# A change to a kernel

A Trainium2 kernel in raw Bass. Each change is traced through the code before it is run; then its result is given, and at the end why.

## The inputs

From the reference program:

~~~python
D_MODEL = 1024
BATCH = 1
SEQ = 256
DEPTH = 2
HEAD_DIM = 64
D_FF = 2816
MACARON_WEIGHT = 0.5
NORM_EPS = 1e-6
QBLK = 128
GATHER_QBLK = 16
NEG_INF = -1e30
FORCE_SCORE = 1e9
REL_BUCKETS = 32
REL_MAX_DIST = 1024
A_SLOT = 0
C_SLOT = 8
D_SLOT = 16
REL_SLOTS = 24
A_HEADS = 8
A_KV_HEADS = 2
A_WINDOW = 128
B_HEADS = 8
MLA_Q_RANK = 256
MLA_KV_RANK = 128
MLA_NOPE = 64
MLA_ROPE = 32
MLA_V = 64
ROPE_THETA = 10000.0
C_HEADS = 8
C_KV_HEADS = 2
CMP_BLOCK = 32
CMP_STRIDE = 16
CMP_HIDDEN = 256
SEL_BLOCK = 64
SEL_TOPK = 8
NSA_WINDOW = 256
D_HEADS = 8
MOBA_BLOCK = 256
MOBA_TOPK = 3
AB_COLS = (A_HEADS * HEAD_DIM, A_KV_HEADS * HEAD_DIM, A_KV_HEADS * HEAD_DIM, MLA_Q_RANK, MLA_KV_RANK, MLA_ROPE)
CD_COLS = (C_HEADS * HEAD_DIM,) + (C_KV_HEADS * HEAD_DIM,) * 6 + (3 * C_HEADS,) + (D_HEADS * HEAD_DIM,) * 3
AB_OUT = A_HEADS * HEAD_DIM + B_HEADS * MLA_V
CD_OUT = C_HEADS * HEAD_DIM + D_HEADS * HEAD_DIM
kernel_name = 'hybrid_swa_mla_nsa_moba_macaron'
def setup_inputs(seed: int = 0) -> dict:
    key = jax.random.key(seed)
    keys = iter(jax.random.split(key, 64))
    def normal(shape, scale):
        return scale * jax.random.normal(next(keys), shape, jnp.float32)
    def dense(fan_in, fan_out):
        return normal((fan_in, fan_out), fan_in ** -0.5)
    def gain(n):
        return 1.0 + normal((n,), 0.05)
    def add_ffn(d, prefix):
        d[prefix + '_pre'] = gain(D_MODEL)
        d[prefix + '_post'] = gain(D_MODEL)
        d[prefix + '_wg'] = dense(D_MODEL, D_FF)
        d[prefix + '_wu'] = dense(D_MODEL, D_FF)
        d[prefix + '_wd'] = dense(D_FF, D_MODEL)
    d = {}
    d['x'] = normal((BATCH, SEQ, D_MODEL), 1.0)
    d['rel_bias_table'] = normal((REL_BUCKETS, REL_SLOTS), 0.3)
    add_ffn(d, 'l0_ffn1')
    d['l0_mix_pre'] = gain(D_MODEL)
    d['l0_mix_post'] = gain(D_MODEL)
    d['l0_w_in'] = dense(D_MODEL, sum(AB_COLS))
    d['l0_sinks'] = normal((A_HEADS,), 0.5)
    d['l0_mla_q_norm'] = gain(MLA_Q_RANK)
    d['l0_mla_w_uq'] = dense(MLA_Q_RANK, B_HEADS * (MLA_NOPE + MLA_ROPE))
    d['l0_mla_kv_norm'] = gain(MLA_KV_RANK)
    d['l0_mla_w_ukv'] = dense(MLA_KV_RANK, B_HEADS * (MLA_NOPE + MLA_V))
    d['l0_w_out'] = dense(AB_OUT, D_MODEL)
    add_ffn(d, 'l0_ffn2')
    add_ffn(d, 'l1_ffn1')
    d['l1_mix_pre'] = gain(D_MODEL)
    d['l1_mix_post'] = gain(D_MODEL)
    d['l1_w_in'] = dense(D_MODEL, sum(CD_COLS))
    d['l1_nsa_pe_k'] = normal((CMP_BLOCK, HEAD_DIM), 0.3)
    d['l1_nsa_pe_v'] = normal((CMP_BLOCK, HEAD_DIM), 0.3)
    d['l1_nsa_wk1'] = dense(CMP_BLOCK * HEAD_DIM, CMP_HIDDEN)
    d['l1_nsa_wk2'] = dense(CMP_HIDDEN, HEAD_DIM)
    d['l1_nsa_wv1'] = dense(CMP_BLOCK * HEAD_DIM, CMP_HIDDEN)
    d['l1_nsa_wv2'] = dense(CMP_HIDDEN, HEAD_DIM)
    d['l1_w_out'] = dense(CD_OUT, D_MODEL)
    add_ffn(d, 'l1_ffn2')
    return d
def setup_inputs(seed=0):
    import zlib
    import numpy as np
    out = dict(_drawn_inputs(seed))
    spreads = {}
    factors = {'l0_sinks': 7.022,
     'l0_ffn2_post': 3.419,
     'l1_ffn1_post': 3.712,
     'l1_nsa_pe_k': 5.097,
     'l1_ffn2_pre': 2.966,
     'l1_ffn2_post': 4.397,
     'l1_mix_post': 3.24}
    for name, (base, spread) in spreads.items():
        noise = np.random.default_rng([zlib.crc32(name.encode()), seed]).standard_normal(out[name].shape)
        drawn = base * np.exp(spread * noise) if base else spread * noise
        out[name] = jnp.asarray(drawn.astype(out[name].dtype))
    for name, factor in factors.items():
        out[name] = (out[name] * factor).astype(out[name].dtype)
    return out
~~~

## The kernel

This version passes the check below. Parts that the changes do not touch are left out, as marked.

~~~python
import math
from contextlib import ExitStack
import numpy as np
import concourse.bass as bass
from concourse import mybir
F32 = mybir.dt.float32
F32R = mybir.dt.float32r
ALU = mybir.AluOpType
ACT = mybir.ActivationFunctionType
AX = mybir.AxisListType.X
P = 128
SEQ = 256
TILES = SEQ // P
D = 1024
KD = D // P
# ... lines 16 to 38 left out
MAIN = KD * 512
# ... lines 40 to 44 left out
def buckets():
    n = np.arange(SEQ)
    nf = np.maximum(n, 1).astype(np.float32)
    exact = BUCKETS // 2
    large = exact + (np.log(nf / np.float32(exact)) / np.float32(math.log(MAX_DIST / exact))
                     * np.float32(BUCKETS - exact)).astype(np.int32)
    return np.where(n < exact, n, np.minimum(large, BUCKETS - 1))
def trunk(nc, a, out):
    n_mix0 = len(MIX0_BLOCKS) + 3
    n_mix1 = len(MIX1_BLOCKS) + 2
    counts = {"l0_mix": n_mix0, "l1_mix": n_mix1}
    first_block, n = {}, 0
    for s in STAGES:
        first_block[s] = n
        n += counts.get(s, FBLOCKS)
    total_blocks = n
    def main_dmas(n):
        for s in STAGES:
            if s in FFNS and first_block[s] <= n < first_block[s] + FBLOCKS:
                return 0 if n < len(FIRST_PIECES) else 2
# ... lines 65 to 72 stand in the diff
    def first_count(n, i):
        if i in WITH_MAIN[n]:
            return True, 2 * n + WITH_MAIN[n].index(i) + 1
        return False, sum(len(sizes) - 2 for sizes in FIRST_PIECES[:n]) + sum(j not in WITH_MAIN[n] for j in range(i)) + 1
    job_counts = [("ka", 1), ("lat", 3), ("qa", 2), ("kvk", 1), ("ks", 1), ("kvv", 1), ("qc", 2),
                  ("kw", 1), ("qd", 2), ("kd", 2)]
    job_base, n = {}, 0
    for name, k in job_counts:
        job_base[name] = n
        n += k
    XT_GROUPS = ((0,), (1, 2), (3, 4), (5, 6, 7))
    TURNS = {name: i for i, name in enumerate(("norm1", "out0", "norm2", "norm3", "norm4", "out1", "norm5"))}
    proj_base = {"w_in0": 0, "w_in1": 2 * len(MIX0_BLOCKS)}
    rstd_base, n = {}, 0
    for name, k in [("pre0", 2), ("post0", 2), ("pre1", 2), ("lat", 4), ("post1", 2), ("pre2", 2), ("post2", 2),
                    ("pre3", 2), ("post3", 2), ("pre4", 2), ("post4", 2), ("pre5", 2), ("post5", 2)]:
        rstd_base[name] = n
        n += k
    n_rstd = n
    ss_of, n = {}, 0
# ... lines 93 to 102 left out
    with ExitStack() as ctx:
        def sb(name, shape, dt=F32):
            return ctx.enter_context(nc.sbuf_tensor(name, shape, dt))
        def sem(name):
            return ctx.enter_context(nc.semaphore(name))
# ... lines 108 to 120 left out
        xt_hi = sb("xt_hi", [P, KD, SEQ], F32R)
# ... lines 122 to 130 left out
        heads = sb("heads", [P, 2 * DOWN])
# ... lines 132 to 164 left out
        first_gain = first_x[:, 0:KD]
        first_xt = first_x[:, KD:].rearrange("p (k t) -> p k t", k=KD)
# ... lines 167 to 195 left out
        zk = logit[:, :, :].rearrange("p a b -> p (a b)")[:, 0:480].rearrange("p (m g c) -> p m g c", m=16, g=2)
        zv = probt[:, :, :].rearrange("p a b -> p (a b)")[:, 0:480].rearrange("p (m g c) -> p m g c", m=16, g=2)
        vcmp = h[:, :, :].rearrange("p g (a d) -> p g a d", a=4)
        branch = h[:, :, :].rearrange("p t c -> p (t c)").rearrange("p (h d) -> p h d", h=HEADS)
        def bias_of_slot(slot, keys):
            first = bias[:, slot, keys - 1:keys]
            return bass.AP(tensor=first.tensor, offset=first.offset, ap=[list(first.ap[0]), [-1, keys]])
        def score_bank(u):
            return ps[:, u % 3, :]
        def turned_bank(u):
            return ps[:, 3 + u % 3, :]
        def copied_by_act(u):
            return u // UNITS != ATT["mla"] and u % HEADS in (0, 2)
        def copied(u):
            mine = copied_by_act(u)
            return (pt_by_act if mine else pt_copied), sum(copied_by_act(v) == mine for v in range(u + 1))
        def prob_slot(u):
            return logit[:, u % 6, :] if u % 6 < 3 else gpost[:, (u % 6 - 3) * SEQ:(u % 6 - 2) * SEQ]
        def probt_slot(u):
# ... lines 215 to 221 stand in the diff
        main_landed = [sem("main_landed0"), sem("main_landed1")]
        down_landed, end_landed = sem("down_landed"), sem("end_landed")
        gpost_landed = sem("gpost_landed")
        rows_stored, first_bias_landed, bias_landed = sem("rows_stored"), sem("first_bias_landed"), sem("bias_landed")
        main_hi, main_lo = sem("main_hi"), sem("main_lo")
        d_hi, d_lo = sem("d_hi"), sem("d_lo")
        end_ready, end_h, end_l = sem("end_ready"), sem("end_h"), sem("end_l")
        const_step, table_loaded = sem("const_step"), sem("table_loaded")
        ss_ready, ms_ready, rstd_ready = sem("ss_ready"), sem("ms_ready"), sem("rstd_ready")
        y_ready = sem("y_ready")
        y_scaled, x_new = sem("y_scaled"), sem("x_new")
        xt_ready, xt_h, xt_done = sem("xt_ready"), sem("xt_h"), sem("xt_done")
        t_ready, t_hi, t_done = sem("t_ready"), sem("t_hi"), sem("t_done")
        gu_ready, silu_done, h_ready = sem("gu_ready"), sem("silu_done"), sem("h_ready")
        ht_ready, ht_h, ht_l = sem("ht_ready"), sem("ht_h"), sem("ht_l")
        down_used = sem("down_used")
        rows_step = sem("rows_step")
        proj_ready, proj_out = sem("proj_ready"), sem("proj_out")
        up_ready, up_q_out, kv_out = sem("up_ready"), sem("up_q_out"), sem("kv_out")
# ... lines 241 to 266 left out
        def wait_block_used(eng, n, g=lambda c, k: c):
# ... lines 268 to 271 left out
            if s in FFNS:
                eng.wait_ge(gu_ready, g(2 * (FFNS.index(s) * FBLOCKS + m + 1), 2))
            elif s == "l0_mix":
                if m < len(MIX0_BLOCKS):
                    eng.wait_ge(proj_ready, 2 * (m + 1))
                elif m == len(MIX0_BLOCKS):
                    eng.wait_ge(up_ready, 8)
                else:
                    eng.wait_ge(y_ready, 4 + 3 + (m - len(MIX0_BLOCKS) - 1))
            elif m >= len(MIX1_BLOCKS):
                eng.wait_ge(y_ready, 16 + 3 + (m - len(MIX1_BLOCKS)))
            elif isinstance(MIX1_BLOCKS[m], str):
                eng.wait_ge(hid_ready, 1 + sum(isinstance(b, str) for b in MIX1_BLOCKS[:m]))
            else:
                eng.wait_ge(proj_ready, proj_base["w_in1"] + 2 * (1 + sum(not isinstance(b, str) for b in MIX1_BLOCKS[:m])))
# ... lines 287 to 302 left out
        def first_piece(n, i):
            lo = 512 * first_start(n, i)
            return lambda b: b[:, n, lo:lo + 512 * FIRST_PIECES[n][i]]
# ... lines 306 to 323 left out
                       job_base["kvv"]: 1}
        MLA_TURNS = [(0, 0), (1, 0), (0, 2), (1, 2), (0, 4), (1, 4), (0, 6), (1, 6)]
        MLA_BANKS = (6, 1, 7, 0, 6, 7, 6, 7)
        def mla_bank(j):
            return ps[0:MLA_K, MLA_BANKS[j], :].rearrange("p (k t) -> p k t", k=2)
        t_banks = []
        for job in range(sum(k for _, k in job_counts)):
            t_banks.append(SPARE_BANKS.get(job, 6 + sum(j not in SPARE_BANKS for j in range(job)) % 2))
        def t_bank(job):
            return ps[:, t_banks[job], 0:SEQ]
        def t_bank_four(job):
            return ps[:, t_banks[job], :].rearrange("p (k t) -> p k t", k=4)
        def stacked_q(t, par):
            rows, others = slice(64 * par, 64 * par + 64), slice(64 * (1 - par), 64 * (2 - par))
            slots = stack_q.rearrange("p (k par) c -> p par k c", par=2)[:, par, :, t * P:(t + 1) * P]
            return t_bank_four(job_base["qa"] + t)[rows, :, :], slots[rows, :, :], slots[others, :, :]
        def mixed_q(i, par):
            rows, others = slice(64 * par, 64 * par + 64), slice(64 * (1 - par), 64 * (2 - par))
            slots = mix_q.rearrange("p (i k par) c -> p i par k c", i=2, par=2)[:, i, par, :, :]
# ... lines 343 to 348 stand in the diff
            queue.dma_start(first_x[:, cols], a["first_x"][:, cols]).then_inc(first_x_landed[i], 16)
        def load_bias(queue, first, count, landed):
            src = bass.AP(tensor=rows_dram.tensor, offset=first * ROW, ap=[[1, P], [ROW, count], [1, SEQ]])
            queue.dma_start(bias[:, 0:count, :], src).then_inc(landed, 16)
        @block.sync
        def _(sp):
            def first_main(n, i):
                k, size = first_start(n, i), FIRST_PIECES[n][i]
                sp.dma_start(raw[:, n, 512 * k:512 * (k + size)], a["first_main"][:, n, 512 * k:512 * (k + size)])\
                  .then_inc(first_landed[n][i], 16)
            def load_x(t):
# ... lines 360 to 373 stand in the diff
                dst = raw[:, n % 2, :].rearrange("p (k two c) -> p k two c", two=2, c=FB)
                for i, part in enumerate(("wg", "wu")):
                    src = a[f"{w}_{part}"].rearrange("(k p) n -> p k n", p=P)[:, :, cols]
                    sp.dma_start(dst[:, :, i, :], src).then_inc(main_landed[n % 2], 16)
            def ffn_down(w, j):
                rows = a[f"{w}_wd"].rearrange("(j c p) n -> j p c n", p=P, c=FC)
                src = rows[j] if isinstance(j, int) else rows[bass.ds(j, 1)].rearrange("o p c n -> (o p) c n")
                sp.dma_start(raw_down[:, :].rearrange("p (c n) -> p c n", c=FC), src).then_inc(down_landed, 16)
            def ring_wait(n):
                if n >= 2:
                    sp.wait_ge(main_lo, 2 * (n - 1))
            def down_wait(d):
                if d >= 1:
                    sp.wait_ge(d_lo, 2 * d)
            first_blocks()
            for s_no, s in enumerate(STAGES):
                n0 = first_block[s]
                if s in FFNS:
                    d0 = FFNS.index(s) * FBLOCKS
                    for j in range(PEEL):
                        ring_wait(n0 + j)
                        if n0 + j >= len(FIRST_PIECES):
# ... lines 396 to 449 left out
        def _(pool):
# ... lines 451 to 473 left out
            def rotate(x1, x2, cos, sin, tmp):
                for i, (u, v) in enumerate(((x1, cos), (x2, sin), (x2, cos), (x1, sin))):
                    rope_op(pool.tensor_tensor(tmp[i], u, v, ALU.mult))
# ... lines 477 to 526 left out
            for r in range(n_rstd):
# ... lines 528 to 561 left out
                            rows, others = slice(64 * par, 64 * par + 64), slice(64 * (1 - par), 64 * (2 - par))
                            _, hi, _ = moba_slots(i, par)
                            pool.wait_ge(moba_hi, 5 + 2 * i + par)
                            pool.tensor_copy(hi[others, :, :], hi[rows, :, :]).then_inc(moba_doubled, 1)
                            pool.wait_ge(moba_doubled, 2 * i + par + 1)
                    add_branch(0, OUT_BEFORE["slc"])
                    add_branch(2, OUT_BEFORE["win"])
                    split_both(first_block["l1_mix"] + len(MIX1_BLOCKS) + 1)
                size = D if not lat <= r < lat + 4 else (MLA_Q if r < lat + 2 else MLA_KV)
                c = ss_of[r]
                if ss_of.get(r + 1, n_ss) == c + 2:
                    pool.wait_ge(ss_ready, c + 2)
                    pool.tensor_scalar(meansq[:, r:r + 1], sumsq[:, c:c + 1], sumsq[:, c + 1:c + 2], D * EPS, ALU.add,
                                       ALU.add).then_inc(ms_ready, 1)
                else:
                    pool.wait_ge(ss_ready, c + 1)
                    pool.tensor_scalar(meansq[:, r:r + 1], sumsq[:, c:c + 1], 1.0 / size, EPS, ALU.mult, ALU.add)\
                        .then_inc(ms_ready, 1)
                pool.wait_ge(ms_ready, r + 1)
                pool.tensor_tensor(rstd[:, r:r + 1], meansq[:, r:r + 1], half[:, :], ALU.pow).then_inc(rstd_ready, 1)
# ... lines 582 to 588 stand in the diff
                if tables[0] > 0:
                    act.wait_ge(table_loaded, tables[0])
                act.activation(spare[:, :], ident[:, 0:1], func).then_inc(table_loaded, 1)
                tables[0] += 1
            load_table(ACT.Silu)
            def load_gpost(s):
                act.dma_start(gpost[:, :], bass.AP(tensor=a[f"{s}_post"].tensor, offset=0, ap=[[0, P], [1, D]]))\
                   .then_inc(gpost_landed, 16)
            def split_main(n, g=lambda c, k: c, which=(0, 1)):
                act.wait_ge(main_landed[n % 2], g(landed_value(n), 32))
                wait_block_used(act, n - 2, g)
                for i in which:
                    part = pieces(n)[i]
                    act.activation(part(w_hi), part(raw), ACT.Copy).then_inc(main_hi, 1)
            def split_late(n):
                act.wait_ge(main_landed[n % 2], landed_value(n))
                wait_block_used(act, n - 2)
                for i in range(2):
                    part = quarter(n, i)
                    act.activation(part(w_hi), part(raw), ACT.Copy).then_inc((first_hi, main_hi)[i], 1)
                part = pieces(n)[1]
                act.activation(part(w_hi), part(raw), ACT.Copy).then_inc(main_hi, 1)
            def split_first(n, i):
                act.wait_ge(first_landed[n][i], 16)
                part = first_piece(n, i)
                act.activation(part(w_hi), part(raw), ACT.Copy).then_inc((first_hi, main_hi)[first_count(n, i)[0]], 1)
            def turned_hi(name, t, gain=None, groups=range(len(XT_GROUPS))):
                base = TURNS[name]
                for i in groups:
                    group = XT_GROUPS[i]
                    act.wait_ge(xt_ready, 8 * base + 4 * t + i + 1)
                    for k in group:
                        kw = {} if gain is None else {"scale": gcol[:, gain + k:gain + k + 1]}
                        act.activation(xt_hi[:, k, t * P:(t + 1) * P], xt_bank(name, t, k), ACT.Copy, **kw)\
                           .then_inc(xt_h, 1)
            def x_squares(s_no, t):
                r = ss_of[rstd_base[f"pre{s_no}"] + t]
# ... lines 626 to 639 stand in the diff
                    if t == 1:
                        act.wait_ge(y_scaled, 4 * s_no + part + 1)
                    r = ss_of[rstd_base[f"post{s_no}"] + t] + part
                    act.activation(ps[:, ((4, 7), (0, 1))[t][part], :], ps[:, 2 * t + part, :], ACT.Square,
                                   accum_out=sumsq[:, r:r + 1]).then_inc(ss_ready, 1)
            def join(s_no, meanwhile):
                if STAGES[s_no] not in FFNS:
                    load_table(ACT.Silu)
                    act.wait_ge(xt_done, 16 * TURNS["out0" if s_no == 1 else "out1"] + 16)
                if s_no == 0:
                    act.wait_ge(small_landed, 16)
                y_squares(s_no, 0)
                more = s_no + 1 < len(STAGES)
                if STAGES[s_no] in FFNS:
                    meanwhile()
                if more:
                    turned_hi(f"norm{s_no + 1}", 0, gain=8 * (s_no + 1))
                if STAGES[s_no] not in FFNS:
                    meanwhile()
# ... lines 659 to 666 left out
            def ffn(u, s_no):
# ... lines 668 to 688 left out
                def down_rows(jc, part, g):
                    if isinstance(jc, int) and jc == FBLOCKS - 1:
                        act.wait_ge(end_landed, 16 * (u + 1))
                        act.activation(down_part(end_hi, part), down_part(raw_end, part), ACT.Copy).then_inc(d_hi, 1)
                        return
                    if part == 0:
                        act.wait_ge(down_landed, g(16 * (u * (FBLOCKS - 1) + jc + 1), 16))
                    act.activation(down_part(down_hi, part), down_part(raw_down, part), ACT.Copy).then_inc(d_hi, 1)
                def behind(jc, g):
                    turned_h(jc, g)
                    for part in range(2):
                        down_rows(jc, part, g)
                def step(jc, g, which=(0, 1)):
                    if jc >= 1:
                        behind(jc - 1, g)
                    silu(jc, 0, g)
                    split_main(n0 + jc + 1, g, which)
                    silu(jc, 1, g)
                def fixed(c, k):
# ... lines 708 to 719 stand in the diff
                if u == 0:
                    first_step()
                else:
                    step(0, fixed, which=(1,))
                step(1, fixed)
                with act.Fori(0, (FBLOCKS - PEEL) // 2) as i:
                    for q in range(2):
                        step(2 + q, lambda c, k, i=i: c + (2 * k if k != 32 else 32) * i)
                behind(FBLOCKS - 2, fixed)
                silu(FBLOCKS - 1, 0, fixed)
                for part in range(2):
                    down_rows(FBLOCKS - 1, part, fixed)
                turned_end(0)
                if n0 + FBLOCKS < total_blocks:
                    split_main(n0 + FBLOCKS)
                silu(FBLOCKS - 1, 1, fixed)
                join(s_no, lambda: turned_end(1))
            def project_out(j0, s_no, copies, tiles=range(TILES)):
                for t in tiles:
# ... lines 739 to 914 left out
        def _(pe):
# ... lines 916 to 948 left out
            def product(n, t, width, bank, lo=None, chunks=None, midway={}, span=range(KD)):
                for k in span:
                    if k in midway:
                        midway[k]()
                    if chunks is not None:
                        pe.wait_ge(xt_done, 16 * TURNS[chunks] + 8 * t + k + 1)
                    late = n == first_block["l1_mix"] + 6
                    if late and k == 0:
                        pe.wait_ge(first_lo, FIRST_SPLITS + 1)
                    elif late and k == KD // 4:
                        pe.wait_ge(main_lo, 2 * n + 1)
                    elif k % (KD // 2) == 0:
                        half_no = k // (KD // 2)
                        pe.wait_ge(main_lo, (2 * n + 1 if lo is None else lo) + half_no)
                    ins = three(ps[:, bank, 0:width], xt_hi[:, k, t * P:(t + 1) * P], xt_lo[:, k, t * P:(t + 1) * P],
                                main_view(w_hi, n, k, width), main_view(w_lo, n, k, width), k == 0, k == KD - 1)
                return ins
            def first_terms(n, chunks, tiles):
                for k in chunks:
                    piece = [i for i in range(len(FIRST_PIECES[n])) if first_start(n, i) == k]
                    for i in piece:
# ... lines 970 to 976 stand in the diff
                        pe.wait_ge(first_x_lo, k + 1)
                    for t in tiles:
                        mm(ps[:, 4 + t, :], xt_lo[:, k, t * P:(t + 1) * P], main_view(w_hi, n, k, 512), False, False)
                    for i in piece:
                        with_main, count = first_count(n, i)
                        pe.wait_ge((first_lo, main_lo)[with_main], count)
                    for t in tiles:
                        ins = mm(ps[:, 4 + t, :], xt_hi[:, k, t * P:(t + 1) * P], main_view(w_lo, n, k, 512), False,
                                 k == KD - 1)
                        if k == KD - 1:
                            ins.then_inc(gu_ready, 1)
            def ffn(u, s_no):
                n0, d0 = first_block[STAGES[s_no]], u * FBLOCKS
                def gate_up(jc, g, tiles=range(TILES)):
                    n = n0 + jc
                    first = isinstance(jc, int) and jc == 0
                    for t in tiles:
                        if d0 + jc >= 1:
                            pe.wait_ge(h_ready, g(2 * (d0 + jc - 1) + t + 1, 2))
# ... lines 996 to 1014 left out
                usual, at_end = (ht_hi, ht_lo, down_hi, down_lo), (end_ht_hi, end_ht_lo, end_hi, end_lo)
                def down(jc, g, tiles=range(TILES)):
                    pe.wait_ge(ht_l, g(d0 + jc + 1, 1))
                    for part in range(2):
                        pe.wait_ge(d_lo, g(2 * (d0 + jc) + part + 1, 2))
                        for t in tiles:
                            ins = rows_product(jc, t, part, usual)
                    if TILES - 1 in tiles:
                        ins.then_inc(down_used, 1)
                def down_end(t, part):
                    pe.wait_ge(*((end_l, u + 1), (ht_l, d0 + FBLOCKS))[t])
                    pe.wait_ge(d_lo, 2 * (d0 + FBLOCKS - 1) + part + 1)
                    rows_product(FBLOCKS - 1, t, part, at_end).then_inc(y_ready, 1)
                def fixed(c, k):
                    return c
                def turn_first():
                    pe.wait_ge(h_ready, 2)
                    for t in range(TILES):
                        for c in range(FC):
                            at = c * SEQ + t * P
# ... lines 1035 to 1041 stand in the diff
                    for t in range(TILES):
                        pe.wait_ge(h_ready, t + 1)
                        first_terms(1, range(0, 4), (t,))
                    turn_first()
                    for t in range(TILES):
                        first_terms(1, range(4, 8), (t,))
                if u == 0:
                    first_blocks()
                else:
                    gate_up(0, fixed)
                    gate_up(1, fixed)
                down(0, fixed)
                gate_up(2, fixed)
                down(1, fixed)
                with pe.Fori(0, (FBLOCKS - PEEL) // 2 - 1) as i:
                    for q in range(2):
                        def looped(c, k, i=i):
                            return c + 2 * k * i
                        gate_up(PEEL + q, looped)
                        down(PEEL + q - 1, looped)
# ... lines 1062 to 1144 left out
                    if turned and n == count + LAG_T - 1:
                        pe.wait_ge(logits_ready, base + count)
                        pe.wait_ge(head_out, OUT_BEFORE[parts[-1][0]] + 1)
                        if turned == "out1":
                            pe.wait_ge(branch_added, 4)
                        turn_whole(attn, 0, turned)
                    if n >= LAG_V:
                        values(base + n - LAG_V)
            def w_out(turned, n, s_no, heads_out):
                def turn_other():
                    pe.wait_ge(xt_done, 16 * TURNS[turned] + KD)
                    pe.wait_ge(head_out, heads_out)
                    turn_whole(attn, 1, turned)
                aside = {(0, 0): {KD // 2: turn_other}, (1, 0): {KD - 2: lambda: turn_x(s_no + 1, 0)}}
                for t in range(TILES):
                    for part in range(2):
                        ins = product(n + part, t, 512, 2 * t + part, chunks=turned, midway=aside.get((t, part), {}))
                        ins.then_inc(y_ready, 1)
            def keep_busy(count):
# ... lines 1164 to 1170 stand in the diff
            project(n0 + 1, 2, 384, 2)
            def turn_k_and_latents():
                pe.wait_ge(proj_out, OUT["w_in0"][1])
                turn_pairs("ka", lambda t, k: stage[:, t, 768:768 + P], 1)
                turn_pairs("lat", lambda t, k: stage[:, t, k * P:(k + 1) * P] if k < 2 else latent[:, t, 0:P], 3)
            def turn_queries(t):
                pe.wait_ge(proj_out, OUT["w_in0"][2] - 1 + t)
                job = job_base["qa"] + t
                turn(job, [(t_bank_four(job)[:, k, :], stage[:, t, 256 + k * P:256 + (k + 1) * P]) for k in range(4)])
            project(n0 + 2, 4, 384, 0, between=turn_k_and_latents, beside={4: lambda: turn_queries(0)})
            n = n0 + len(MIX0_BLOCKS)
            pe.wait_ge(t_done, job_base["lat"] + 3)
            pe.wait_ge(main_lo, 2 * n + 1)
            for t in range(TILES):
                for b in range(2):
                    if t == 0 and b == 1:
                        turn_queries(1)
                    for k in range(2):
                        cols = slice(k * 768 + b * 384, k * 768 + b * 384 + 384)
# ... lines 1190 to 1323 left out
        def _(dve):
# ... lines 1325 to 1338 left out
            def split_first(n, i):
                part = first_piece(n, i)
                with_main, count = first_count(n, i)
                dve.wait_ge((first_hi, main_hi)[with_main], count)
                dve.tensor_tensor(part(w_lo), part(raw), part(w_hi).bitcast(F32), ALU.subtract)\
                   .then_inc((first_lo, main_lo)[with_main], 1)
            def turned_lo(name, t, gain=None, chunks=range(KD)):
                for k in chunks:
# ... lines 1347 to 1349 left out
                    hi = xt_hi[:, k, t * P:(t + 1) * P].bitcast(F32)
# ... lines 1351 to 1353 left out
                    else:
                        ins = dve.scalar_tensor_tensor(lo, xt_bank(name, t, k), gcol[:, gain + k:gain + k + 1], hi,
                                                       ALU.mult, ALU.subtract)
# ... lines 1357 to 1359 left out
            def y_scale(s_no, t):
# ... lines 1361 to 1364 left out
                for part in range(2):
                    cols = slice(part * 512, part * 512 + 512)
                    dve.wait_ge(ss_ready, ss_of[r + t] + part + 1)
                    dve.scalar_tensor_tensor(xn[:, t, cols], ps[:, 2 * t + part, :], weight, gpost[:, cols],
                                             ALU.mult, ALU.mult).then_inc(y_scaled, 1)
            def x_update(s_no, t):
                r = rstd_base[f"post{s_no}"]
                dve.wait_ge(rstd_ready, r + t + 1)
                for part in range(2):
                    cols = slice(part * 512, part * 512 + 512)
                    dve.wait_ge(y_scaled, 4 * s_no + 2 * t + part + 1)
                    dve.scalar_tensor_tensor(x[:, t, cols], xn[:, t, cols], rstd[:, r + t:r + t + 1], x[:, t, cols],
                                             ALU.mult, ALU.add).then_inc(x_new, 1)
# ... lines 1378 to 1392 left out
            def ffn(u, s_no, aside=None):
                n0, d0 = first_block[STAGES[s_no]], u * FBLOCKS
                def mul(jc, t, g):
                    dve.wait_ge(silu_done, g(2 * (d0 + jc) + t + 1, 2))
                    r = rstd_base[f"pre{s_no}"] + t
                    dve.scalar_tensor_tensor(h[:, t, :], ps[:, 4 + t, FB:2 * FB], rstd[:, r:r + 1], h[:, t, :],
                                             ALU.mult, ALU.mult).then_inc(h_ready, 1)
# ... lines 1400 to 1419 left out
                       .then_inc((end_l, ht_l)[t], 1)
                def down_rows(jc, part, g):
                    dve.wait_ge(d_hi, g(2 * (d0 + jc) + part + 1, 2))
                    at_end = isinstance(jc, int) and jc == FBLOCKS - 1
                    rows, hi, lo = (raw_end, end_hi, end_lo) if at_end else (raw_down, down_hi, down_lo)
                    dve.tensor_tensor(down_part(lo, part), down_part(rows, part), down_part(hi, part).bitcast(F32),
                                      ALU.subtract).then_inc(d_lo, 1)
                def behind(jc, g):
                    turned_h(jc, g)
                    for part in range(2):
                        down_rows(jc, part, g)
                def step(jc, g, which=(0, 1)):
                    if jc >= 1:
                        behind(jc - 1, g)
                    mul(jc, 0, g)
                    split_main(n0 + jc + 1, g(2 * (n0 + jc + 1) + 1, 2), which)
                    mul(jc, 1, g)
                    turn_h(jc, g)
                def fixed(c, k):
# ... lines 1439 to 1448 stand in the diff
                    step(0, fixed, which=(1,))
                step(1, fixed)
                if aside:
                    aside()
                with dve.Fori(0, (FBLOCKS - PEEL) // 2) as i:
                    for q in range(2):
                        step(2 + q, lambda c, k, i=i: c + 2 * k * i)
                behind(FBLOCKS - 2, fixed)
                mul(FBLOCKS - 1, 0, fixed)
                for part in range(2):
                    down_rows(FBLOCKS - 1, part, fixed)
                turned_end(0)
                if n0 + FBLOCKS < total_blocks:
                    split_main(n0 + FBLOCKS)
                mul(FBLOCKS - 1, 1, fixed)
                join(s_no, lambda: turned_end(1))
            def link(ins):
                shares[0] += 1
                ins.then_inc(share_step, 1)
# ... lines 1468 to 1512 left out
            def finish_plain(name, col, extra=None, gate_no=None, add=False):
                def columns(t):
                    return slice(UNITS * ATT[name] + HEADS * t, UNITS * ATT[name] + HEADS * (t + 1))
                def shares_of(t):
# ... lines 1517 to 1524 left out
                    if gate_no is not None:
                        link(dve.tensor_tensor(share[:, cols], share[:, cols],
                                               gate[:, t, HEADS * gate_no:HEADS * (gate_no + 1)], ALU.mult))
                def scale(t):
                    weights = spread(share[:, columns(t)], [P, HEADS, HEAD])
                    outs[0] += 1
                    if add:
                        if branches[0] > 0:
                            dve.wait_ge(branch_added, branches[0])
                        branches[0] += 1
                        dve.tensor_tensor(branch, head_bank(t), weights, ALU.mult).then_inc(head_out, 1)
                    else:
                        dst = attn[:, t, col:col + 512].rearrange("p (h d) -> p h d", h=HEADS)
                        dve.tensor_tensor(dst, head_bank(t), weights, ALU.mult).then_inc(head_out, 1)
                return shares_of, scale
            def make_rows():
                dve.wait_ge(const_step, N_CONST)
                dve.wait_ge(rows_landed, 16)
                dve.tensor_scalar(bias_rows, bias_rows, -1.0, None, ALU.mult).then_inc(rows_step, 1)
                dve.wait_ge(small_landed, 16)
# ... lines 1545 to 1555 stand in the diff
            split_main(n0 + 2)
            for g in range(2):
                rows = slice(64 * g, 64 * g + 64)
                dve.wait_ge(stack_hi, g + 1)
                ins = dve.tensor_tensor(stack_k[rows, 1, g, :], t_bank(job_base["ka"])[rows, :],
                                        stack_k[rows, 0, g, :].bitcast(F32), ALU.subtract)
            ins.then_inc(t_done, 1)
            for k in range(3):
                job = job_base["lat"] + k
                dve.wait_ge(t_hi, k + 1)
                dve.scalar_tensor_tensor(lat_lo[:, k, :], t_bank(job), gcol[:, G_Q + k:G_Q + k + 1],
                                         lat_hi[:, k, :].bitcast(F32), ALU.mult, ALU.subtract).then_inc(t_done, 1)
            split_main(n0 + 3)
            lat = rstd_base["lat"]
            def queries_lo(t):
                for par in range(2):
                    src, hi, lo = stacked_q(t, par)
                    dve.wait_ge(stack_hi, 2 * t + par + 3)
                    ins = dve.scalar_tensor_tensor(lo, src, scale_a, hi.bitcast(F32), ALU.mult, ALU.subtract)
                ins.then_inc(t_done, 1)
            def latent_queries(b):
                dve.wait_ge(up_ready, 1 + b)
                dve.tensor_scalar(mla_q[:, 0, 4 * b:4 * b + 4, :], ps[:, 2 + b, 0:384].rearrange("p (h c) -> p h c", h=4),
                                  rstd[:, lat:lat + 1], None, ALU.mult).then_inc(up_q_out, 1)
# ... lines 1580 to 1588 left out
            def latent_kv(t, values):
# ... lines 1590 to 1595 left out
                dve.tensor_scalar(dst, src, rstd[:, lat + 2 + t:lat + 3 + t], None, ALU.mult).then_inc(kv_out, 1)
            def turned_mla(j):
                _, hh = MLA_TURNS[j]
                dve.wait_ge(mla_turned, j + 1)
                dve.tensor_scalar(mla_qt[0:MLA_K, hh:hh + 2, :], mla_bank(j), -MLA_K ** -0.5, None, ALU.mult)\
# ... lines 1601 to 1656 left out
            for i in range(2):
                for par in range(2):
                    src, hi, lo = mixed_q(i, par)
                    dve.wait_ge(mix_hi, 2 * i + par + 3)
                    ins = dve.scalar_tensor_tensor(lo, src, scale_a, hi.bitcast(F32), ALU.mult, ALU.subtract)
# ... lines 1662 to 1705 left out
            for t in range(TILES):
# ... lines 1707 to 1709 left out
                dve.tensor_tensor(cmp_view(t), cmp_view(t), ok, ALU.mult).then_inc(cmp_p_ready, 1)
                link(dve.reciprocal(cmp_sum[:, t, :], cmp_sum[:, t, :]))
                link(dve.tensor_tensor(cmp_sum[:, t, :], cmp_sum[:, t, :], gate[:, t, 0:HEADS], ALU.mult))
# ... lines 1713 to 1720 left out
            for name, hi_count in (("qd", 1), ("kd", 5)):
                for i in range(2):
                    job = job_base[name] + i
                    for par in range(2):
# ... lines 1725 to 1728 left out
                        if name == "qd":
                            ins = dve.scalar_tensor_tensor(q[others, :, :], src, scale_a, q[rows, :, :].bitcast(F32),
                                                           ALU.mult, ALU.subtract)
# ... lines 1732 to 1735 left out
            def compressed_out(t):
                dve.wait_ge(cmp_o_ready, t + 1)
                outs[0] += 1
                dve.tensor_tensor(attn[:, t, 0:512].rearrange("p (h d) -> p h d", h=HEADS), head_bank(t),
                                  spread(cmp_sum[:, t, :], [P, HEADS, HEAD]), ALU.mult).then_inc(head_out, 1)
# ... lines 1741 to 1764 left out
def laid_out(inputs):
# ... lines 1766 to 1769 left out
    first_main = np.stack([gate, up], axis=3).transpose(0, 2, 1, 3, 4).reshape(P, 2, MAIN)
# ... lines 1771 to 1779 left out
    return {"first_x": first_x, "first_main": first_main, "small": np.concatenate(small, axis=1), "bias_rows": rows}
# ... lines 1781 to 1795 left out
~~~

## The check

Each version is built for the chip and then run in the instruction-level simulator with its race detector on. The run must end, and the outputs must be finite and agree with the reference within bounds. A version can fail by a data race, a semaphore race, a deadlock, NaN or inf, wrong values, a read of memory that it has not written, or a refusal by the build. The simulator fills memory that was never written with NaN and refuses most reads of bytes that still belong to an earlier tile.

## Change 1, to the kernel above

~~~diff
--- before.py
+++ after.py
@@ -65,8 +65,8 @@
         return 2 if n == first_block["l0_mix"] + len(MIX0_BLOCKS) else 1
     def landed_value(n):
         return 16 * sum(main_dmas(m) for m in range(n % 2, n + 1, 2))
-    FIRST_PIECES = ((1, 1, 2, 2, 2), (2, 2, 2, 2))
-    WITH_MAIN = ((3, 4), (1, 3))
+    FIRST_PIECES = ((1, 1, 1, 1, 2, 2), (1, 1, 1, 1, 2, 2))
+    WITH_MAIN = ((4, 5), (3, 5))
     FIRST_SPLITS = sum(len(sizes) - 2 for sizes in FIRST_PIECES)
     def first_start(n, i):
         return sum(FIRST_PIECES[n][:i])
@@ -215,7 +215,7 @@
             return probt[:, u % 4, :] if u % 4 < 3 else gpost[:, 3 * SEQ:4 * SEQ]
         x_landed = [sem(f"x_landed{t}") for t in range(TILES)]
         first_x_landed = [sem(f"first_x_landed{i}") for i in range(len(FIRST_PIECES[0]))]
-        first_x_hi, first_x_lo = sem("first_x_hi"), sem("first_x_lo")
+        first_x_hi, first_x_lo, first_x_dve = sem("first_x_hi"), sem("first_x_lo"), sem("first_x_dve")
         first_landed = [[sem(f"first_landed{n}_{i}") for i in range(len(m))] for n, m in enumerate(FIRST_PIECES)]
         first_hi, first_lo = sem("first_hi"), sem("first_lo")
         small_landed, rows_landed = sem("small_landed"), sem("rows_landed")
@@ -343,6 +343,9 @@
             return t_bank_two(job_base["qc"] + i)[rows, :, :], slots[rows, :, :], slots[others, :, :]
         def t_bank_two(job):
             return ps[:, t_banks[job], :].rearrange("p (k t) -> p k t", k=2)
+        BY_DVE = 2
+        def x_is_high(eng, k):
+            eng.wait_ge(*((first_x_dve, k + 1) if k < BY_DVE else (first_x_hi, k + 1 - BY_DVE)))
         def load_first_x(queue, i):
             k, size = first_start(0, i), FIRST_PIECES[0][i]
             cols = slice(0 if i == 0 else KD + k * SEQ, KD + (k + size) * SEQ)
@@ -360,14 +363,14 @@
                 sp.dma_start(x[:, t, :], a["x"][0, t * P:(t + 1) * P, :]).then_inc(x_landed[t], 16)
             def first_blocks():
                 first_main(0, 0)
-                first_main(0, 1)
-                for i in range(2, len(FIRST_PIECES[0])):
+                for i in range(1, len(FIRST_PIECES[0])):
                     load_first_x(sp, i)
                     first_main(0, i)
                 load_x(0)
                 first_main(1, 0)
+                first_main(1, 1)
                 load_x(1)
-                for i in range(1, len(FIRST_PIECES[1])):
+                for i in range(2, len(FIRST_PIECES[1])):
                     first_main(1, i)
             def ffn_main(w, j, n):
                 cols = bass.ds(j * FB, FB) if not isinstance(j, int) else slice(j * FB, (j + 1) * FB)
@@ -582,7 +585,6 @@
         @block.scalar
         def _(act):
             load_first_x(act, 0)
-            load_first_x(act, 1)
             act.wait_ge(const_step, 2)
             tables = [0]
             def load_table(func):
@@ -626,14 +628,16 @@
                 act.activation(xn[:, t, :], x[:, t, :], ACT.Square, accum_out=sumsq[:, r:r + 1]).then_inc(ss_ready, 1)
             def first_norm():
                 for i in range(len(FIRST_PIECES[0])):
-                    act.wait_ge(first_x_landed[i], 16)
-                    for k in range(first_start(0, i), first_start(0, i) + FIRST_PIECES[0][i]):
+                    if first_start(0, i) >= BY_DVE:
+                        act.wait_ge(first_x_landed[i], 16)
+                    for k in range(max(first_start(0, i), BY_DVE), first_start(0, i) + FIRST_PIECES[0][i]):
                         act.activation(xt_hi[:, k, :], first_xt[:, k, :], ACT.Copy, scale=first_gain[:, k:k + 1])\
                            .then_inc(first_x_hi, 1)
                     split_first(0, i)
                 act.wait_ge(x_landed[0], 16)
                 x_squares(0, 0)
                 split_first(1, 0)
+                split_first(1, 1)
             def y_squares(s_no, t):
                 for part in range(2):
                     act.wait_ge(y_ready, y_value(s_no, t, part))
@@ -708,12 +712,13 @@
                     return c
                 def first_step():
                     silu(0, 0, fixed)
-                    split_first(1, 1)
                     act.wait_ge(x_landed[1], 16)
                     x_squares(0, 1)
                     split_first(1, 2)
+                    split_first(1, 3)
                     silu(0, 1, fixed)
-                    split_first(1, 3)
+                    split_first(1, 4)
+                    split_first(1, 5)
                     act.dma_start(bias_rows, a["bias_rows"]).then_inc(rows_landed, 16)
                     act.dma_start(small[:, :], a["small"]).then_inc(small_landed, 16)
                     load_gpost(STAGES[0])
@@ -970,7 +975,7 @@
                         with_main, count = first_count(n, i)
                         pe.wait_ge((first_hi, main_hi)[with_main], count)
                     if n == 0:
-                        pe.wait_ge(first_x_hi, k + 1)
+                        x_is_high(pe, k)
                     for t in tiles:
                         mm(ps[:, 4 + t, :], xt_hi[:, k, t * P:(t + 1) * P], main_view(w_hi, n, k, 512), k == 0, False)
                     if n == 0:
@@ -1035,7 +1040,9 @@
                             ins = pe.transpose(ps[:, 6, at:at + P], h[:, t, c * P:(c + 1) * P], ident[:, :])
                     ins.then_inc(ht_ready, 1)
                 def first_blocks():
-                    first_terms(0, range(0, 4), range(TILES))
+                    first_terms(0, range(0, 1), range(TILES))
+                    keep_busy(2)
+                    first_terms(0, range(1, 4), range(TILES))
                     for chunks in (range(4, 6), range(6, 8)):
                         for t in range(TILES):
                             first_terms(0, chunks, (t,))
@@ -1164,7 +1171,7 @@
                 for _ in range(count):
                     pe.transpose(ps[:, 0, 0:P], ident[:, :], ident[:, :])
             pe.wait_ge(const_step, 2)
-            keep_busy(13)
+            keep_busy(24)
             ffn(0, 0)
             n0 = first_block["l0_mix"]
             project(n0, 0, 416, 4, s_no=1)
@@ -1439,10 +1446,11 @@
                     return c
                 def first_step():
                     mul(0, 0, fixed)
-                    split_first(1, 1)
                     split_first(1, 2)
+                    split_first(1, 3)
                     mul(0, 1, fixed)
-                    split_first(1, 3)
+                    split_first(1, 4)
+                    split_first(1, 5)
                 if u == 0:
                     first_step()
                 else:
@@ -1545,11 +1553,16 @@
                 dve.tensor_scalar(neg_sinks[:, :], sinks, -1.0, None, ALU.mult).then_inc(neg_sinks_ready, 1)
             for i in range(len(FIRST_PIECES[0])):
                 for k in range(first_start(0, i), first_start(0, i) + FIRST_PIECES[0][i]):
-                    dve.wait_ge(first_x_hi, k + 1)
+                    if k < BY_DVE:
+                        dve.wait_ge(first_x_landed[k], 16)
+                        dve.tensor_scalar(xt_hi[:, k, :], first_xt[:, k, :], first_gain[:, k:k + 1], None, ALU.mult)\
+                           .then_inc(first_x_dve, 1)
+                    x_is_high(dve, k)
                     dve.scalar_tensor_tensor(xt_lo[:, k, :], first_xt[:, k, :], first_gain[:, k:k + 1],
                                              xt_hi[:, k, :].bitcast(F32), ALU.mult, ALU.subtract).then_inc(first_x_lo, 1)
                 split_first(0, i)
             split_first(1, 0)
+            split_first(1, 1)
             ffn(0, 0, make_rows)
             n0 = first_block["l0_mix"]
             split_main(n0 + 1, which=(1,))
~~~

### Trace

1. The diff in order.
 - `FIRST_PIECES` becomes six pieces per block (starts 0,1,2,3,4,6), and `WITH_MAIN` becomes ((4,5),(3,5)).
 - A semaphore `first_x_dve` is added.
 - `BY_DVE = 2` and `x_is_high` are added.
 - SP now issues `load_first_x` for pieces 1 to 5 and `first_main(1, 1)` before `load_x(1)`.
 - ACT drops `load_first_x(act, 1)`.
 - `first_norm` waits on `first_x_landed[i]` only for starts of 2 and up, makes `xt_hi` only for k of 2 and up, and also runs `split_first(1, 1)`.
 - `first_step` on ACT and on DVE covers pieces 2 to 5 of block 1.
 - PE waits through `x_is_high`, adds `keep_busy(2)` after chunk 0, and starts with 24 warm transposes in bank 0.
 - DVE makes `xt_hi` for k = 0 and 1 with `tensor_scalar`.

2. Do the piece counts still add up? Both tuples sum to 8 chunks. `first_count` gives block 0 pieces 0 to 3 first counts 1 to 4, and pieces 4 and 5 main counts 1 and 2. Block 1 pieces 0, 1, 2, 4 get first counts 5, 6, 7, 8, and pieces 3 and 5 get main counts 3 and 4. `FIRST_SPLITS` = 4 + 4 = 8, so the late wait `FIRST_SPLITS + 1` is 9, one above the last first count. The arithmetic is consistent.

3. Are the splits issued in that order? ACT: (0,0) to (0,5), (1,0), (1,1), then (1,2), (1,3), `silu(0, 1)`, (1,4), (1,5). The first_hi increments go 1 to 8 and main_hi 1 to 4. DVE runs the same order, `mul(0, 0)`, (1,2), (1,3), `mul(0, 1)`, (1,4), (1,5). Each count is raised by one engine in the order its waiters expect. `ring_wait(2)` needs main_lo 2, which is piece (0,5), the last of block 0; `ring_wait(3)` needs 4, which is piece (1,5). Raw slots are therefore reloaded only after every piece was read.

4. Could the order block? PE after chunk work on block 0 gives gu_ready for tile 0, ACT runs silu(0,0) and DVE mul(0,0), h_ready reaches 1, and PE takes block 1 chunks 0 to 3 for tile 0. Those need pieces 0 to 3, all split before silu(0,1) on ACT and before mul(0,1) on DVE. silu(0,1) needs tile 1 of block 0, which PE finished before block 1. Chunks 4 to 7 come after h_ready 2 and need pieces 4 and 5, split next. No cycle.

5. Are all loads present? First-x pieces: 0 by ACT, 1 to 5 by SP. Weights: block 0 pieces 0 to 5, block 1 pieces 0, 1, then 2 to 5. Every piece has its own semaphore from lists sized by `len`. No piece is missing.

6. Is the DVE half correct? For k = 0, `dve.wait_ge(first_x_landed[k], 16)` waits on piece 0, whose columns are `slice(0, KD + SEQ)`, hence gain plus chunk 0. For k = 1 piece 1 carries chunk 1, since pieces 0 and 1 have size 1. `tensor_scalar` reads fp32 SBUF with a [P,1] scalar and writes `xt_hi`, an F32R SBUF tile; this is legal for VectorE. The next DVE instruction reads `xt_hi` back, and `x_is_high(dve, k)` waits on `first_x_dve` k+1, which covers the same-engine read the Trainium skill's VectorE page warns about. For k = 2 to 7 the wait is `first_x_hi` 1 to 6, and ACT raises it exactly six times. DVE has itself waited on the gain.

7. PE: does any read of `xt_hi` escape? Chunks 0 and 1 wait on `first_x_dve` 1 and 2, the rest on `first_x_hi` 1 to 6. `keep_busy(2)` writes bank 0, columns 0 to 127, while the open sums sit in banks 4 and 5. The first reader or writer of bank 0 in another role comes after y work begins, later on the PE queue. The open accumulation is untouched.

8. What has ACT waited for when it makes chunk 2? The removed unconditional `act.wait_ge(first_x_landed[i], 16)` used to cover i = 0 and 1. Running `first_norm`: i = 0 has start 0, `0 >= BY_DVE` is false, no wait; range(max(0,2), 1) is empty; `split_first(0, 0)` waits on `first_landed[0][0]`. i = 1: no x wait, range(2, 2) empty, `split_first(0, 1)` waits on `first_landed[0][1]`. i = 2: wait on `first_x_landed[2]`, then `act.activation(xt_hi[:, 2, :], first_xt[:, 2, :], ACT.Copy, scale=first_gain[:, 2:3])`.

9. Who writes `first_gain[:, 2:3]`? `first_gain = first_x[:, 0:KD]`, and only the i = 0 transfer includes columns 0 to 7: `slice(0 if i == 0 else KD + k * SEQ, ...)`. Piece 2 writes from column 8 + 512 on. So the gain arrives under `first_x_landed[0]` alone, on ACT's own DMA queue.

10. Does another ACT wait imply `first_x_landed[0]`? Before the chunk 2 activation ACT waits on `const_step` 2, `table_loaded`, `first_landed[0][0]`, `first_landed[0][1]` and `first_x_landed[2]`. The three landing semaphores belong to SP transfers. `table_loaded` is ACT's own. `const_step` counts constants and its producers are left out, though nothing printed ties them to this transfer. Neither `first_x_dve` nor `first_x_lo`, which would carry DVE's knowledge of piece 0, is waited on by ACT here.

11. Can issuing the transfer from ACT stand in for a wait? The Trainium skill's DMA page on completion order says a transfer is known to have landed only when its own semaphore holds the full 16, and that nothing orders DMAs across the 16 engines. Piece 2 landing on the SP row proves nothing about piece 0 on the ACT row. The read of gain columns 2 to 7 and the DMA write of columns 0 to 7 are unordered, for six activations.

12. In practice piece 0 is issued first and probably lands before piece 2, so values would likely be right, which rules out wrong values or NaN as the leading outcome. The race detector looks at ordering, and there is none between the DMA write and the ACT read. Counts, PSUM use and queue order all closed, so the forecast is a data race on `first_x` columns 0 to 7 between the piece 0 load and ACT's scale operand at chunk 2.

Verdict before the run: it fails with a data race (chance of passing: 9 in 100).

### Result

The version failed with a data race.

~~~text
RaceCondition: Single-core race (core 0)
READ(heads) without proper synchronization with prior op WRITE(heads) that updates first_x_landed0 to 16, but this READ only waited on first_x_landed0 >= 0. The prior op is SDMA packets on HWDGE queue of Activation (qActDynamicHW) engines 0,1,2,3,4,5,6,7,8,9,10,11,12,13,14,15 (#0 on engine 0).
Prior Instruction I-661 : ACT DMACopy out=[dt.float32@heads_set:[[4096, 128], [1, 264]]] in=[dt.float32@in_first_x_set:[[2056, 128], [1, 264]]] queue=qActDynamicHW mode=Copy oob_is_err=True cce_op=AluOpType.bypass single_packet=False ant_dge_precooked=True  update:S[first_x_landed0]+=16
Current Instruction I-669 : ACT Activation wait:S[first_x_landed2]>=16 out=[dt.float32r@xt_hi_set+512:[[2048, 128], [1, 256]]] in=[dt.float32@heads_set+520:[[4096, 128], [1, 256]], 0, dt.float32@heads_set+2:[[4096, 128], [1, 1]], 0] func=ActivationFunctionType.Copy  update:S[first_x_hi]++1
~~~

## Trying a fix

Steps 8 to 11 found this. I-661 is ACT's piece 0 load, 264 columns; I-669 is the chunk 2 activation. Its scale at heads_set+2 is gain column 2, while its only landing wait, `first_x_landed2`, covers heads_set+520. ACT needs its own wait on `first_x_landed[0]` before the first scale.

~~~diff
--- before.py
+++ after.py
@@ -629,5 +629,5 @@
             def first_norm():
                 for i in range(len(FIRST_PIECES[0])):
-                    if first_start(0, i) >= BY_DVE:
+                    if i == 0 or first_start(0, i) >= BY_DVE:
                         act.wait_ge(first_x_landed[i], 16)
                     for k in range(max(first_start(0, i), BY_DVE), first_start(0, i) + FIRST_PIECES[0][i]):
~~~

ACT now waits for the full 16 of piece 0 before anything in `first_norm`, so all six scale reads of the gain follow its landing; chunk waits on pieces 2 to 5 stay. ACT issued that load itself earlier, so the wait cannot deadlock, and no count changes. DVE already waits for piece 0 at k = 0. The remaining risk is a second fault that the early stop hid, perhaps in left-out lines; the printed counts close. Chance of passing: 91 in 100.

The patched version passed the check.

The run confirms that the wait closes the race and that no second fault shows in the simulator; the patched version was not run on a chip. It cures the fault. The wait stands earlier than needed: `split_first(0, 0)` and `split_first(0, 1)` follow it without reading the gain. The kernel before the change waited there too. "ACT needs its own wait on `first_x_landed[0]`" is too strong: a wait on `first_x_dve` 1 would carry DVE's.

## Why change 1 failed

The rule that decides the case is that a reader must be ordered, directly or through another engine, after the landing of the transfer, as by a wait for the full count of 16 on the transfer's own semaphore, and that neither queue nor issue order alone stands in for it. It comes from the Trainium skill's DMA page. Before the change, the unconditional `act.wait_ge(first_x_landed[i], 16)` protected the scale reads, since it ran for i = 0 too. A chip is exposed too: if piece 0 lands late, ACT scales by stale bytes. How often that would happen was not tried.

The trace in hindsight. The forecast before the first run was right, and by the true cause: steps 8 to 11 decided it.

Step 10 is false where it says that before the chunk 2 activation ACT waits on "`table_loaded`". The printed wait stands under `if tables[0] > 0`, and the one printed call before that point runs with `tables[0]` at 0, so no such wait is made. The conclusion is unaffected.

Step 10 left open the producers of `const_step`, which are left out; the message settles that they give no order. Step 7 on the later users of bank 0 rested partly on left-out lines; the patched version, with the same `keep_busy` calls, settles that in the simulator only.

To carry over. When part of a loop's work moves to another engine and its waits become conditional, list every operand the remaining iterations read and check that the engine is still ordered after each one's load. A side operand such as a gain packed into the first transfer depends on a wait that seems to belong to the moved work.
